# A change to a kernel

A Trainium2 kernel in Tile. Each change is traced through the code before it is run; then its result is given, and at the end why.

## The inputs

From the reference program:

~~~python
D_MODEL = 1024
BATCH = 1
SEQ = 256
DEPTH = 2
GRID_W = 64
CTX_LEN = 256
QBLOCK = 128
ROPE_THETA = 10000.0
NORM_EPS = 1e-6
N_MOD = 6
MIX_WIDTH = D_MODEL
HEAD_DIM = 64
GQA_HEADS = 8
GQA_KV_HEADS = 2
GQA_GROUP = GQA_HEADS // GQA_KV_HEADS
GQA_WIDTH = GQA_HEADS * HEAD_DIM
DIFF_HEADS = 4
DIFF_QK_DIM = HEAD_DIM // 2
DIFF_V_DIM = HEAD_DIM
DIFF_WIDTH = DIFF_HEADS * DIFF_V_DIM
MLA_HEADS = 4
MLA_Q_RANK = 192
MLA_KV_RANK = 128
MLA_NOPE_DIM = 64
MLA_ROPE_DIM = 32
MLA_V_DIM = 64
MLA_WIDTH = MLA_HEADS * MLA_V_DIM
IN_SPLITS = (GQA_HEADS * HEAD_DIM, GQA_KV_HEADS * HEAD_DIM, GQA_KV_HEADS * HEAD_DIM,
             DIFF_HEADS * 2 * DIFF_QK_DIM, DIFF_HEADS * 2 * DIFF_QK_DIM, DIFF_HEADS * DIFF_V_DIM,
             MLA_Q_RANK, MLA_KV_RANK, MLA_ROPE_DIM)
IN_WIDTH = sum(IN_SPLITS)
D_FF_DENSE = 2816
N_EXPERTS = 8
TOP_K = 2
D_FF_EXPERT = 1792
kernel_name = "hybrid_diffusion_prefix_block"
~~~

The reference program's inputs, by name, type and shape:

~~~text
x: float32 [1, 256, 1024]
c: float32 [1, 1024]
ctx: float32 [1, 256, 1024]
c_ctx: float32 [1024]
w_mod: float32 [2, 1024, 6144]
b_mod: float32 [2, 6144]
g_attn: float32 [2, 1024]
g_ffn: float32 [2, 1024]
w_in: float32 [2, 1024, 1888]
w_out: float32 [2, 1024, 1024]
gqa_gq: float32 [2, 64]
gqa_gk: float32 [2, 64]
diff_lq1: float32 [2, 32]
diff_lk1: float32 [2, 32]
diff_lq2: float32 [2, 32]
diff_lk2: float32 [2, 32]
diff_gsub: float32 [2, 64]
mla_gcq: float32 [2, 192]
mla_gckv: float32 [2, 128]
mla_wuq: float32 [2, 192, 384]
mla_wukv: float32 [2, 128, 512]
ffn_w_in: float32 [1, 1024, 5632]
ffn_w_out: float32 [1, 2816, 1024]
moe_router: float32 [1, 1024, 8]
moe_w_in: float32 [1, 8, 1024, 3584]
moe_w_out: float32 [1, 8, 1792, 1024]
g_final: float32 [1024]
~~~

## The kernel

This version passes the check below. Parts that the changes do not touch are left out, as marked.

~~~python
import math
from contextlib import ExitStack
import numpy as np
import concourse.bass as bass
import concourse.tile as tile
from concourse import mybir
F32 = mybir.dt.float32
F32R = mybir.dt.float32r
I32 = mybir.dt.int32
AF = mybir.ActivationFunctionType
ALU = mybir.AluOpType
AX = mybir.AxisListType
PSUM = bass.MemoryType.PSUM
P = 128
D = 1024
KC = D // P
NTOK = 512
SEQ = 256
GRID_W = 64
EPS = 1e-6
W_IN = 1888
FF = 2816
NE = 8
FE = 1792
C_ID = 0
C_TRI = 128
C_IOTA = 256
C_BLK = 384
C_SEL = C_BLK + 2
C_ROW = C_SEL + 6
C_ONE = C_ROW + 4
C_DOWN = C_ONE + 2
C_R64 = C_DOWN + NE
C_R32 = C_R64 + 2 * 2 * 64
C_END = C_R32 + 2 * 2 * 32
# ... lines 36 to 52 left out
    rows = (t // GRID_W).astype(np.float32)
# ... lines 54 to 65 left out
class Net:
    def __init__(self, tc, a, out):
        self.tc, self.nc, self.a, self.out = tc, tc.nc, a, out
        self.background = None
    def split(self, raw, hi, lo, scale=None):
        nc = self.nc
        if scale is None:
            nc.scalar.copy(out=hi, in_=raw)
            return nc.vector.tensor_tensor(out=lo, in0=raw, in1=hi.bitcast(F32), op=ALU.subtract)
        else:
            nc.scalar.activation(out=hi, in_=raw, func=AF.Copy, scale=scale)
            nc.vector.scalar_tensor_tensor(out=lo, in0=raw, scalar=scale, in1=hi.bitcast(F32),
                                           op0=ALU.mult, op1=ALU.subtract)
    def rstd(self, pool, ss, n):
        v = self.nc.vector
        m = ss.shape[1]
        y = pool.tile([P, 40], F32, tag="rsy", name="rsy")[:, 0:m]
        t = pool.tile([P, 40], F32, tag="rst", name="rst")[:, 0:m]
# ... lines 84 to 92 left out
    def mm3(self, out, ah, al, bh, bl, first, last):
        t = self.nc.tensor
        t.matmul(out, lhsT=ah, rhs=bh, start=first, stop=False)
        t.matmul(out, lhsT=ah, rhs=bl, start=False, stop=False)
        t.matmul(out, lhsT=al, rhs=bh, start=False, stop=last)
    def setup(self, sp):
        nc, a = self.nc, self.a
        cp = self.cp
        cc = sp.tile([16, P], F32, tag="cc", name="cc")
# ... lines 102 to 104 left out
        self.c = cp.tile([P, C_END], F32, tag="consts", name="consts")
        q.dma_start(self.c[:, 0:P], a["consts"][:, 0:P])
        self.ident = self.c[:, C_ID:C_ID + P]
        small = sp.tile([36, P], F32, tag="small", name="small")
# ... lines 109 to 113 left out
        bias = sp.tile([96, P], F32, tag="bias", name="bias")
        q.dma_start(bias, a["b_mod"].rearrange("l (k p) -> (l k) p", p=P))
        gcq = sp.tile([4, 96], F32, tag="gcq", name="gcq")
        q.dma_start(gcq, a["mla_gcq"].rearrange("l (k p) -> (l k) p", p=96))
        q.dma_start(self.c[:, P:C_END], a["consts"][:, P:C_END])
        self.cols = cp.tile([P, 148], F32, tag="cols", name="cols")
        self.sc = cp.tile([P, KC, 32], F32, tag="sc", name="sc")
        self.gcqc = cp.tile([96, 4], F32, tag="gcqc", name="gcqc")
        nc.gpsimd.memset(self.sc, 0.0)
        ps = self.ps.tile([P, 512], F32, tag="tr", name="ps_c")
# ... lines 124 to 126 left out
        ps = self.ps.tile([P, 512], F32, tag="tr", name="ps_small")
# ... lines 128 to 134 left out
    def setup_rows(self):
        nc, a = self.nc, self.a
        cp = self.cp
        q = nc.scalar
        self.gqk = cp.tile([P, 2, 2, 64], F32, tag="gqk", name="gqk")
        for j, n in enumerate(("gqa_gq", "gqa_gk")):
            q.dma_start(self.gqk[:, j], a[n].rearrange("l d -> (l d)")[None, :].to_broadcast([P, 128])
                        .rearrange("p (l d) -> p l d", l=2))
        self.bm = cp.tile([24, 512], F32, tag="bm", name="bm")
        q.dma_start(self.bm, a["b_mod"].rearrange("l (j n) -> (l j) n", n=512))
    def lambdas(self, sp):
        nc, cp, a = self.nc, self.cp, self.a
        lq = sp.tile([P, 4, 2, 32], F32, tag="lq", name="lq")
# ... lines 148 to 150 left out
        pr = sp.tile([P, 4, 32], F32, tag="lpr", name="lpr")
        nc.vector.tensor_tensor(out=pr[:, 0:2], in0=lq[:, 0], in1=lq[:, 1], op=ALU.mult)
        nc.vector.tensor_tensor(out=pr[:, 2:4], in0=lq[:, 2], in1=lq[:, 3], op=ALU.mult)
        ls = sp.tile([P, 4], F32, tag="lsum", name="lsum")
        nc.vector.tensor_reduce(out=ls, in_=pr, axis=AX.X, op=ALU.add)
        nc.scalar.activation(out=ls, in_=ls, func=AF.Exp)
        self.nlam = cp.tile([P, 2], F32, tag="nlam", name="nlam")
        self.gsub = cp.tile([P, 2], F32, tag="gsub", name="gsub")
# ... lines 159 to 163 left out
    def mod_gate(self, l, m):
# ... lines 165 to 167 left out
        acc = self.ps.tile([P, 512], F32, tag="mod", name=f"mod{l}{m}")
        for g in range(4):
            raw = self.rawp.tile([P, 2, D], F32, tag="raw", name=f"wm{l}{m}{g}")
# ... lines 171 to 179 left out
        self.gp[l, m] = cp.tile([P, 512], F32, tag=f"gp{m}", name=f"gp{l}{m}")
        nc.scalar.copy(out=self.gp[l, m], in_=acc)
    def product(self, acc, q, k, rhs, start, stop):
        self.nc.tensor.matmul(acc[32 * q:32 * q + 32, :], lhsT=self.sc[:, k, :], rhs=rhs, start=start, stop=stop,
                              tile_position=(0, 32 * q))
    def mod_half(self, l, m, half):
        nc, cp = self.nc, self.cp
        w = self.a["w_mod"][l].rearrange("(k p) n -> p k n", p=P)
        o = cp.tile([P, 4, 2], F32, tag=f"AB{m}{l}{half}", name=f"AB{l}{m}{half}")
        (self.B if m in (0, 3) else self.A)[l, m, half] = o
        acc = self.ps.tile([P, 512], F32, tag="mod" if self.modtag == "mod" or m else "pv", name=f"mod{l}{m}{half}")
        n0 = m * D + half * 512
        for g in range(2):
            raw = self.rawp.tile([P, 4, 512], F32, tag="raw", name=f"wm{l}{m}{half}{g}")
# ... lines 194 to 196 left out
        part = self.partp.tile([P, 512], F32, tag="part", name=f"part{l}{m}{half}")
        nc.scalar.copy(out=part, in_=acc)
        pc = self.ps.tile([P, 512], F32, tag=self.modtag, name=f"modc{l}{m}{half}")
# ... lines 200 to 202 left out
        def col(n):
            return self.cols[:, n + 4 * half:n + 4 * half + 4][:, :, None].to_broadcast([P, 4, 2])
# ... lines 205 to 208 left out
    def later_mods(self, jobs):
# ... lines 210 to 212 left out
        for m, half in jobs:
            ns = 1 if m > 1 else 2
            n0 = m * D + half * 512
            if m in (2, 5) and half == 0:
                gp = self.gp[l, m] = self.cp.tile([P, 512], F32, tag=f"gp{m}", name=f"gp{l}{m}")
# ... lines 218 to 221 left out
            acc = self.accp.tile([P, 2, 512], F32, tag="macc", name=f"macc{l}{m}{half}")
            left = 0
            for g in range(2):
                raw = self.rawp.tile([P, 4, 512], F32, tag="raw", name=f"wm{l}{m}{half}{g}")
# ... lines 226 to 239 left out
            ps = self.ps.tile([P, 512], F32, tag="mod", name=f"mod{l}{m}{half}")
# ... lines 241 to 252 left out
    def mod_columns(self, l, m, half, ps, rows):
        nc = self.nc
        o = self.cp.tile([P, 4, 2], F32, tag=f"AB{m}{l}{half}", name=f"AB{l}{m}{half}")
        (self.B if m in (0, 3) else self.A)[l, m, half] = o
        ns = rows // 64
        part = self.accp.tile([P, 256], F32, tag="part", name=f"part{l}{m}{half}")
        nc.scalar.copy(out=part[0:rows], in_=ps[0:rows, 0:256])
        pc = self.ps.tile([P, 512], F32, tag="mod", name=f"modc{l}{m}{half}")
# ... lines 261 to 265 left out
            def col(n):
                c0 = n + 4 * half + 2 * u
                return self.cols[:, c0:c0 + 2][:, :, None].to_broadcast([P, 2, ns])
# ... lines 269 to 272 left out
    def tick(self):
        if self.background:
            next(self.background, None)
    def shift_scale(self, l, m, k, st):
        half, j = k // 4, k % 4
        return self.A[l, m + 1, half][:, j, 1 - st:2 - st], self.B[l, m, half][:, j, 1 - st:2 - st]
    def gate_rows(self, pool, l, m, st, bank=None):
        nc = self.nc
        t = pool.tile([P, D], F32, tag="gate", name=f"gate{l}{m}{st}")
        if l:
            tv = t.rearrange("p (h u n) -> p h u n", h=2, u=2)
            for u in range(2):
                ps = self.ps.tile([P, 512], F32, tag=bank or BANKS["gate"], name=f"gr{l}{m}{st}{u}")
# ... lines 286 to 289 left out
        for half in range(2):
            ps = self.ps.tile([P, 512], F32, tag=bank or BANKS["gate"], name=f"gr{l}{m}{st}{half}")
# ... lines 292 to 295 left out
    def norms(self, pool, xs, name):
        nc = self.nc
        ss = pool.tile([P, len(xs)], F32, tag="nss", name=f"ss{name}")
        out = []
        for i, x in enumerate(xs):
            xn = pool.tile([P, D], F32, tag="xn", name=f"xn{name}{i}")
# ... lines 302 to 308 left out
    def norm_t(self, pre, xs, l, m, st, hh, hl, xn=None, ks=range(KC)):
# ... lines 310 to 312 left out
        for k0 in ks[::2]:
            ps = self.ps.tile([P, 512], F32, tag="tr", name=f"nt{n}{k0}")
            h = pre.tile([P, 512], F32, tag="hmod", name=f"hm{n}{k0}")
            for u in range(2):
# ... lines 317 to 320 left out
                A, B = self.shift_scale(l, m, k, st)
# ... lines 322 to 326 left out
    def h_wide(self, pool, name):
        out = []
        for t in ("hh", "hl"):
            x = pool.tile([P, KC, 256], F32R, tag=t, name=f"{t}{name}")
            out.append([x[:, k] for k in range(KC)])
        return out
    def h_tiles(self, pool, name):
        return [[pool.tile([P, 256], F32R, tag=f"{t}{k}", name=f"{t}{name}{k}") for k in range(KC)] for t in ("hh", "hl")]
    def project(self, l, h, c0, n, cs, dest):
# ... lines 336 to 339 left out
        wh, wl = [None] * KC, [None] * KC
        for k0 in range(0, KC, step):
            raw = self.rawp.tile([P, step, n], F32, tag="raw", name=f"wi{l}{c0}{cs[0]}{k0}")
            nc.sync.dma_start(raw, w[:, k0:k0 + step, c0:c0 + n])
            for j in range(0, step, half):
                th = self.wp.tile([P, half, n], F32R, tag="wh", name=f"wih{l}{c0}{cs[0]}{k0}{j}")
                tl = self.wp.tile([P, half, n], F32R, tag="wl", name=f"wil{l}{c0}{cs[0]}{k0}{j}")
# ... lines 347 to 349 left out
        for pair in (cs[i:i + 2] for i in range(0, len(cs), 2)):
            pss = [self.ps.tile([P, 512], F32, tag="mm", name=f"pj{l}{c0}{c}") for c in pair]
# ... lines 352 to 359 left out
    def rope(self, out, x, ct, st, heads, dim, t, tmp):
        v = self.nc.vector
        cb = ct[:, None, :].to_broadcast([P, heads, dim])
        sb = st[:, None, :].to_broadcast([P, heads, dim]).rearrange("p h (i two) -> p h i two", two=2)
        xs = x.rearrange("p h (i two) -> p h i two", two=2)
        ts = tmp.rearrange("p h (i two) -> p h i two", two=2)
        for j in range(2):
            v.tensor_tensor(out=ts[:, :, :, j], in0=xs[:, :, :, 1 - j], in1=sb[:, :, :, j], op=ALU.mult)
        v.tensor_tensor(out=t, in0=x, in1=cb, op=ALU.mult)
        v.tensor_tensor(out=out, in0=t, in1=tmp, op=ALU.add)
    def rope32(self, x, c, heads, name):
        t = self.pp.tile([P, 640], F32, tag="t2", name=f"r2{name}")[:, 0:32 * heads].rearrange("p (h d) -> p h d", d=32)
        tmp = self.pp.tile([P, 640], F32, tag="t1", name=f"r1{name}")[:, 0:32 * heads].rearrange("p (h d) -> p h d", d=32)
        ct = self.c[:, C_R32 + (c - 2) * 32:C_R32 + (c - 1) * 32]
        st = self.c[:, C_R32 + c * 32:C_R32 + (c + 1) * 32]
        self.rope(x, x, ct, st, heads, 32, t, tmp)
    def nat(self, kind, c, n):
        t = self.natp[c].tile([P, n], F32, tag=f"{kind}{c}", name=f"{kind}{self.l}{c}")
        self.n[kind, c] = t
        return t
    def gqa_kv(self, h, cs):
        for c in cs:
            self.nat("gkv", c, 256)
        self.project(self.l, h, 512, 256, cs, lambda c: [(0, 256, self.n["gkv", c])])
    def gqa_q(self, h, cs):
        for c in cs:
            self.nat("gq", c, 512)
        self.project(self.l, h, 0, 512, cs, lambda c: [(0, 512, self.n["gq", c])])
    def gqa_tables(self):
        nc = self.nc
        tab = self.pp.tile([P, 2, 2, 2, 64], F32, tag="tabg", name=f"tabg{self.l}", bufs=1)
# ... lines 391 to 401 left out
    def gqa_prep(self, cs, with_q, tab):
        nc, l = self.nc, self.l
        nh = 10 if with_q else 2
        ss = self.pp.tile([P, 20], F32, tag="gss", name=f"gss{l}{cs[0]}")
        for i, c in enumerate(cs):
            sq = self.pp.tile([P, 640], F32, tag="t1", name=f"gsq{l}{c}").rearrange("p (h d) -> p h d", d=64)
# ... lines 408 to 414 left out
        for i, c in enumerate(cs):
            for j, (kind, f, e) in enumerate((("gq", 0, nh - 2), ("gkv", nh - 2, nh))):
# ... lines 417 to 420 left out
                t = self.pp.tile([P, 640], F32, tag="t2", name=f"gt{l}{c}{j}")[:, 0:64 * n].rearrange("p (h d) -> p h d", d=64)
                if c >= 2:
                    tmp = self.pp.tile([P, 640], F32, tag="t1", name=f"gtm{l}{c}{j}")[:, 0:64 * n].rearrange("p (h d) -> p h d", d=64)
# ... lines 424 to 433 left out
    def diff_kv(self, h, cs):
        for c in cs:
            self.nat("dkv", c, 512)
        self.project(self.l, h, 1024, 512, cs, lambda c: [(0, 512, self.n["dkv", c])])
    def diff_q(self, h, cs):
        for c in cs:
            self.nat("dq", c, 256)
        self.project(self.l, h, 768, 256, cs, lambda c: [(0, 256, self.n["dq", c])])
    def diff_prep(self, cs):
        if cs[0] < 2:
            return
        for c in cs:
            self.rope32(self.n["dq", c].rearrange("p (h d) -> p h d", d=32), c, 8, f"dq{self.l}{c}")
            self.rope32(self.n["dkv", c][:, 0:256].rearrange("p (h d) -> p h d", d=32), c, 8, f"dk{self.l}{c}")
    def mla_weights(self, with_q):
        nc, l, a = self.nc, self.l, self.a
        uqh = uql = None
        if with_q:
            wuq = self.rawp.tile([P, 2, 384], F32, tag="raw", name=f"wuq{l}")
            nc.sync.dma_start(wuq[0:96], a["mla_wuq"][l].rearrange("(k p) n -> p k n", p=96))
            uqh = self.wp.tile([P, 2, 384], F32R, tag="wh", name=f"uqh{l}")
            uql = self.wp.tile([P, 2, 384], F32R, tag="wl", name=f"uql{l}")
            for k in range(2):
                self.split(wuq[0:96, k], uqh[0:96, k], uql[0:96, k], scale=self.gcqc[:, 2 * l + k:2 * l + k + 1])
        wukv = self.rawp.tile([P, 512], F32, tag="raw", name=f"wukv{l}")
        nc.sync.dma_start(wukv, a["mla_wukv"][l])
        ukh = self.wp.tile([P, 512], F32R, tag="wh", name=f"ukh{l}")
        ukl = self.wp.tile([P, 512], F32R, tag="wl", name=f"ukl{l}")
        self.split(wukv, ukh, ukl, scale=self.cols[:, 48 + l:49 + l])
        self.up = uqh, uql, ukh, ukl
    def mla_low(self, h, cs, with_q):
        for c in cs:
            self.n["mr", c] = self.pp.tile([P, 352], F32, tag=f"mr{c % 2 if self.l else c}", name=f"mr{self.l}{c}", bufs=1)
        f = 0 if with_q else 192
        self.project(self.l, h, 1536 + f, 352 - f, cs, lambda c: [(0, 352 - f, self.n["mr", c][:, f:352])])
    def mla_prep(self, cs, with_q):
# ... lines 470 to 472 left out
        for w, c0, n in ((0, 0, 192), (1, 192, 128)):
            if w == 0 and not with_q:
                continue
            ss = self.pp.tile([P, 2], F32, tag="mss", name=f"mss{l}{cs[0]}{w}")
            for i, c in enumerate(cs):
                x = self.n["mr", c][:, c0:c0 + n]
                t = self.pp.tile([P, 640], F32, tag="t1", name=f"msq{l}{c}{w}")
# ... lines 480 to 489 left out
        for i, c in enumerate(cs):
            sl = slice(i * P, (i + 1) * P)
            kr = self.n["mr", c][:, 320:352]
            if c >= 2:
                self.rope32(kr[:, None, :], c, 1, f"mk{l}{c}")
            ps = self.ps.tile([P, 512], F32, tag=BANKS["up", l], name=f"mkv{l}{c}")
            self.mm3(ps, ckh[:, sl], ckl[:, sl], ukh, ukl, True, True)
            pv = ps.rearrange("p (h d) -> p h d", d=128)
            kv = self.nat("mkv", c, 640)
            kn = kv[:, 0:384].rearrange("p (h d) -> p h d", d=96)
            nc.scalar.copy(out=kn[:, :, 0:64], in_=pv[:, :, 0:64])
            nc.scalar.copy(out=kv[:, 384:640].rearrange("p (h d) -> p h d", d=64), in_=pv[:, :, 64:128])
            nc.gpsimd.tensor_copy(out=kn[:, :, 64:96], in_=kr[:, None, :].to_broadcast([P, 4, 32]))
            if not with_q:
                continue
            ps = self.ps.tile([P, 512], F32, tag=BANKS["up", l], name=f"mq{l}{c}")
            for k in range(2):
                self.mm3(ps[:, 0:384], cq[k][0][0:96, sl], cq[k][1][0:96, sl], uqh[0:96, k], uql[0:96, k], k == 0, k == 1)
            q = self.nat("mq", c, 384)
            nc.scalar.copy(out=q, in_=ps[:, 0:384])
            if c >= 2:
                self.rope32(q.rearrange("p (h d) -> p h d", d=96)[:, :, 64:96], c, 4, f"mq{l}{c}")
    def operand(self, name, pool, tag, src, cs, width, scale=None):
        n = len(cs) * P
        ps = self.ps.tile([P, 512], F32, tag="tr", name=name)
        for i, c in enumerate(cs):
            self.nc.tensor.transpose(ps[0:width, i * P:(i + 1) * P], src(c), self.ident)
        h = pool.tile([P, n], F32R, tag=tag, name=name + "h")
        lo = pool.tile([P, n], F32R, tag=tag, name=name + "l")
        self.split(ps[0:width, 0:n], h[0:width], lo[0:width], scale=scale)
        return h, lo
    def score_fn(self, q, k, r0, n):
        rows = slice(r0, r0 + n)
        def sf(s, qi):
            sl = slice(qi * P, (qi + 1) * P)
            self.mm3(s, q[0][rows, sl], q[1][rows, sl], k[0][rows], k[1][rows], True, True)
        return sf
    def transposed(self, name, src, cs):
        ps = self.ps.tile([P, 512], F32, tag="tr", name=name)
        for i, c in enumerate(cs):
            self.nc.tensor.transpose(ps[:, i * P:(i + 1) * P], src(c), self.ident)
        return ps[:, 0:len(cs) * P]
    def gqa_keys(self, name, src, cs):
        nc = self.nc
        ps = self.transposed(name, src, cs)
        n = len(cs) * P
        hi = self.ap_.tile([P, 2, n], F32R, tag="kg", name=name + "h", bufs=1)
        lo = self.ap_.tile([P, n], F32R, tag="k2k", name=name + "l")
        for u in range(2):
            own = slice(64 * u, 64 * u + 64)
            nc.scalar.copy(out=hi[own, u], in_=ps[own])
            nc.vector.tensor_tensor(out=lo[own], in0=ps[own], in1=hi[own, u].bitcast(F32), op=ALU.subtract)
            nc.scalar.copy(out=hi[64 - 64 * u:128 - 64 * u, u], in_=ps[own])
        return hi, lo
    def gqa_queries(self, name, src, cs, scale):
        nc = self.nc
        ps = self.transposed(name, src, cs)
        q = self.ap_.tile([P, 2, len(cs) * P], F32R, tag="qg", name=name)
        for u in range(2):
            own = slice(64 * u, 64 * u + 64)
            nc.scalar.activation(out=q[own, u], in_=ps[own], func=AF.Copy, scale=scale)
            nc.vector.scalar_tensor_tensor(out=q[64 - 64 * u:128 - 64 * u, u], in0=ps[own], scalar=scale,
                                           in1=q[own, u].bitcast(F32), op0=ALU.mult, op1=ALU.subtract)
        return q
    def gqa_scores(self, q, k, u):
        own = slice(64 * u, 64 * u + 64)
        def sf(s, qi):
            sl = slice(qi * P, (qi + 1) * P)
            self.nc.tensor.matmul(s, lhsT=q[:, u, sl], rhs=k[0][:, u], start=True, stop=False)
            self.nc.tensor.matmul(s, lhsT=q[own, u, sl], rhs=k[1][own], start=False, stop=True)
        return sf
    def pairs(self, qcs, kcs):
        n, l = self.n, self.l
        g = {}
        def gqa(i):
            kv = i // 2
            if "k" not in g:
                g["k"] = self.gqa_keys(f"gk{l}", lambda c: n["gkv", c][:, 0:128], kcs)
            fns = []
            for u in range(2):
                j = (2 * i + u) % 4
                if j not in g:
                    g[j] = self.gqa_queries(f"gq{l}{j}", lambda c: n["gq", c][:, P * j:P * j + P], qcs, 64 ** -0.5)
                fns.append([self.gqa_scores(g[j], g["k"], kv)])
            v = [n["gkv", c][:, 128 + 64 * kv:192 + 64 * kv] for c in kcs]
            return fns, (v, v), None
        def diff(i):
            k = self.operand(f"dk{l}{i}", self.ap_, "k2k", lambda c: n["dkv", c][:, P * i:P * i + P], kcs, P)
            q = self.operand(f"dq{l}{i}", self.ap_, "q1k", lambda c: n["dq", c][:, P * i:P * i + P], qcs, P, 32 ** -0.5)
            fns = [[self.score_fn(q, k, 64 * u + 32 * j, 32) for j in range(2)] for u in range(2)]
            v = [[n["dkv", c][:, 256 + P * i + 64 * u:320 + P * i + 64 * u] for c in kcs] for u in range(2)]
            return fns, v, self.nlam[:, l:l + 1]
        def mla(i):
            fns = []
            for h in (2 * i, 2 * i + 1):
                k = self.operand(f"mk{l}{h}", self.ap_, "k2k", lambda c: n["mkv", c][:, 96 * h:96 * h + 96], kcs, 96)
                q = self.operand(f"mq{l}{h}", self.ap_, "q1k", lambda c: n["mq", c][:, 96 * h:96 * h + 96], qcs, 96, 96 ** -0.5)
                fns.append([self.score_fn(q, k, 0, 96)])
            v = [[n["mkv", c][:, 384 + P * i + 64 * u:448 + P * i + 64 * u] for c in kcs] for u in range(2)]
            return fns, v, None
        return [lambda i=i: gqa(i) for i in range(4)] + [lambda i=i: diff(i) for i in range(2)] + [lambda i=i: mla(i) for i in range(2)]
    def pair_steps(self, pairs, st, nk, oT):
        ready = {}
        def operands(i):
            ready[i] = pairs[i]()
        def attend(i):
            fns, v, comb = ready.pop(i)
            self.attend_pair(f"{self.l}{st}{i}", fns, nk, v, comb,
                             self.finish_diff if comb is not None else self.finish_plain, oT[i])
        steps = {f"O{i}": lambda i=i: operands(i) for i in range(8)}
        steps.update({f"A{i}": lambda i=i: attend(i) for i in range(8)})
        steps["E"] = self.finish_late
        return steps
    @staticmethod
    def follow(plan, steps):
        for step in plan.split():
            steps[step]()
    def attend_pair(self, name, score_fns, nk, vs, comb, finish, o):
# ... lines 608 to 611 left out
        acc = self.ps.tile([P, 512], F32, tag="pv", name=f"pv{name}")
        sums = self.ap_.tile([P, 2, 2], F32, tag="sm", name=f"sm{name}") if plain else None
        both = []
        for hi in range(2):
            pt = self.ap_.tile([P, nk, 256], F32, tag="pt", name=f"pt{name}{hi}")
            for q0 in range(0, 2, per):
                ps_ = []
                for si, sf in enumerate(score_fns[hi]):
                    nm = f"{name}{hi}{q0}{si}"
                    s = self.ps.tile([P, 512], F32, tag="s", name=f"s{nm}")
                    st = self.ap_.tile([P, 4], F32, tag="st", name=f"st{nm}")
                    p = self.ap_.tile([P, 512], F32, tag="p", name=f"p{nm}")
                    for u in range(per):
                        sf(s[:, u * nkeys:(u + 1) * nkeys], q0 + u)
                    nc.vector.tensor_reduce(out=st[:, 0:per], in_=s.rearrange("p (u k) -> p u k", u=per), axis=AX.X,
                                            op=ALU.max, negate=True)
                    for u in range(per):
                        o_ = slice(u * nkeys, (u + 1) * nkeys)
                        total = sums[:, q0 + u, hi:hi + 1] if plain else st[:, 2 + u:3 + u]
                        nc.scalar.activation(out=p[:, o_], in_=s[:, o_], func=AF.Exp, bias=st[:, u:u + 1], scale=1.0,
# ... lines 632 to 648 left out
                tp = self.ps.tile([P, 512], F32, tag="tr", name=f"tp{name}{hi}{q0}")
# ... lines 650 to 659 left out
        if plain:
            r = self.ap_.tile([P, 2, 2, 64], F32, tag="rb", name=f"r{name}")
# ... lines 662 to 671 left out
    def finish_late(self):
        if self.late:
            self.late()
        self.late = None
    def finish_plain(self, name, o, acc):
        f = self.ap_.tile([P, 256], F32, tag="rb", name=f"rb{name}")
        self.nc.scalar.copy(out=f, in_=acc[:, 256:512])
        self.nc.vector.tensor_tensor(out=o, in0=acc[:, 0:256], in1=f, op=ALU.mult)
    def finish_diff(self, n, out, acc):
        nc = self.nc
        o = self.ap_.tile([P, 256], F32, tag="do", name=f"do{n}")
        sq = self.ap_.tile([P, 256], F32, tag="dsq", name=f"dsq{n}")
        nc.scalar.copy(out=o, in_=acc[:, 0:256])
        nc.gpsimd.tensor_tensor(out=sq, in0=o, in1=o, op=ALU.mult)
        return lambda: self.norm_heads(n, out, o, sq)
    def norm_heads(self, n, out, o, sq):
        nc = self.nc
        ss_ps = self.ps.tile([P, 512], F32, tag="tr", name=f"dss{n}")
# ... lines 690 to 692 left out
        ss = self.ap_.tile([P, 4], F32, tag="dss", name=f"dsc{n}")
        nc.vector.tensor_copy(ss, ss_ps[:, 0:4])
        r = self.rstd(self.ap_, ss, 64)
        rb = self.ap_.tile([P, 4, 64], F32, tag="dsq", name=f"drb{n}")
        nc.vector.tensor_copy(rb, r[:, :, None].to_broadcast([P, 4, 64]))
        rps = self.ps.tile([P, 512], F32, tag="tr", name=f"drs{n}")
# ... lines 699 to 702 left out
    def out_project(self, l, st, wop, oT, resid, parts, hp=None, wp=None):
# ... lines 704 to 707 left out
        for ks in parts:
# ... lines 709 to 711 left out
            for k0 in ks[::2]:
                raw = self.rawp.tile([P, 2, D], F32, tag="raw", name=f"wo{l}{st}{k0}")
                nc.sync.dma_start(raw, w[:, k0:k0 + 2])
                for k in (k0, k0 + 1):
                    wh[k] = (wp or self.wp).tile([P, D], F32R, tag="wh", name=f"woh{l}{st}{k}")
                    wl[k] = (wp or self.wp).tile([P, D], F32R, tag="wl", name=f"wol{l}{st}{k}")
                    self.split(raw[:, k - k0], wh[k], wl[k])
            for i in range(2):
                sl = slice(i * P, (i + 1) * P)
                for half in range(2):
                    o = slice(half * 512, half * 512 + 512)
                    ps = self.ps.tile([P, 512], F32, tag=BANKS["out", l, st], name=f"op{l}{st}{ks[0]}{i}{half}")
# ... lines 724 to 726 left out
    def gated(self, pool, x, ps, gate, name, soon=False):
        t = pool.tile([P, 512], F32, tag="ot", name=f"ot{name}", bufs=2)
        self.nc.vector.tensor_tensor(out=t, in0=ps, in1=gate, op=ALU.mult)
        (self.nc.vector if soon else self.nc.gpsimd).tensor_tensor(out=x, in0=x, in1=t, op=ALU.add)
    def ffn_group(self, g, streams, fp, rawp, utags, ytags, ys=None, last=True):
# ... lines 732 to 736 left out
        for j in range(2):
            raw = rawp.tile([P, 4, 2, 256], F32, tag="raw", name=f"fi{n}{j}")
# ... lines 739 to 741 left out
        rawo = rawp.tile([P, 2, D], F32, tag="raw", name=f"fo{n}")
# ... lines 743 to 745 left out
        for f in range(2):
            wh, wl = [], []
            for j in range(2):
                th = self.wp.tile([P, 4, 2, P], F32R, tag="wh", name=f"fwh{n}{f}{j}")
                tl = self.wp.tile([P, 4, 2, P], F32R, tag="wl", name=f"fwl{n}{f}{j}")
# ... lines 751 to 754 left out
            for st, sp, (hh, hl), _, _ in streams:
                p = self.ps.tile([P, 512], F32, tag=utags[un % len(utags)], name=f"fp{n}{f}{st}")
# ... lines 757 to 761 left out
                s = sp.tile([P, 256], F32, tag="fs", name=f"fs{n}{f}{st}", bufs=2)
                nc.scalar.activation(out=s, in_=p[:, 0:256], func=AF.Silu)
                nc.vector.tensor_tensor(out=s, in0=s, in1=p[:, 256:512], op=ALU.mult)
                h = sp.tile([P, 256], F32R, tag="fhh", name=f"fhh{n}{f}{st}", bufs=4)
                lo = sp.tile([P, 256], F32R, tag="fhl", name=f"fhl{n}{f}{st}", bufs=4)
# ... lines 767 to 769 left out
        for f in range(2):
            wh = self.wp.tile([P, D], F32R, tag="wh", name=f"foh{n}{f}")
            wl = self.wp.tile([P, D], F32R, tag="wl", name=f"fol{n}{f}")
# ... lines 773 to 776 left out
        for st, sp, _, gate, resid in streams:
            for c in range(2):
                sl = slice(c * P, (c + 1) * P)
                for half in range(2):
# ... lines 781 to 783 left out
                    else:
                        p, first = self.ps.tile([P, 512], F32, tag=ytags[yn % len(ytags)], name=f"y{name}"), True
# ... lines 786 to 794 left out
    def router_terms(self, l):
        nc, cp = self.nc, self.cp
        room = cp.tile([P, 2 * KC + 1, NE], F32, tag="gqk", name="router")
        router, self.rs, self.lb = room[:, 0:KC], room[:, KC:2 * KC], room[:, 2 * KC]
        nc.scalar.dma_start(router, self.a["moe_router"][0].rearrange("(k p) e -> p k e", p=P))
        ps = self.ps.tile([P, 512], F32, tag=BANKS["lb"], name="lgps")
        for k in range(KC):
            A, B = self.shift_scale(l, 3, k, 1)
            nc.vector.tensor_scalar(out=self.rs[:, k], in0=router[:, k], scalar1=A, scalar2=None, op0=ALU.mult)
            nc.tensor.matmul(ps[:, 0:8], lhsT=B.to_broadcast([P, P]), rhs=router[:, k], start=(k == 0), stop=(k == KC - 1))
        nc.vector.tensor_copy(self.lb, ps[:, 0:8])
    def route(self, l, mp, rp, resid):
# ... lines 807 to 809 left out
        lg_ps = self.ps.tile([P, 512], F32, tag="mm", name="lgps2")
        ss = rp.tile([P, 2], F32, tag="nss", name="ssr")
        for i, x in enumerate(resid):
            sq = rp.tile([P, D], F32, tag="xn", name=f"xnr{i}")
# ... lines 814 to 817 left out
            for k0 in (0, 4):
                ps = self.ps.tile([P, 512], F32, tag="tr", name=f"rt{i}{k0}")
                for k in range(4):
                    nc.tensor.transpose(ps[:, k * P:(k + 1) * P], x[:, (k0 + k) * P:(k0 + k + 1) * P], self.ident)
                t = rp.tile([P, 512], F32, tag="rh", name=f"rh{i}{k0}", bufs=4)
# ... lines 823 to 827 left out
        self.xnh, self.xnl = ([mp.tile([P, D], F32R, tag=f"xn{t}{i}", name=f"xn{t}{i}") for i in range(2)] for t in "hl")
        xn = rp.tile([P, D], F32, tag="xn", name="xnm")
# ... lines 830 to 834 left out
        def t(shape, p=rp):
            n[0] += 1
            return p.tile([P] + shape, F32, tag=f"rt{n[0]}", name=f"rtile{n[0]}")
        def b8(x):
            return x[:, :, None].to_broadcast([P, 2, NE])
# ... lines 840 to 859 left out
        both = t([3, NE], mp)
        v.memset(both[:, 0], 0.0)
        v.tensor_tensor(out=both[:, 1:3], in0=sel[0], in1=sel[1], op=ALU.add)
        ps = self.ps.tile([P, 512], F32, tag="mm", name="posps")
# ... lines 864 to 870 left out
        self.pos = mp.tile([P, 2, NE], F32, tag="pos", name="pos")
# ... lines 872 to 875 left out
        def gates():
# ... lines 877 to 882 left out
            self.gates = mp.tile([P, 2, NE], F32, tag="gates", name="gates")
# ... lines 884 to 887 left out
            ps = self.ps.tile([P, 512], F32, tag="tr", name="mostps")
# ... lines 889 to 892 left out
            self.most = mp.tile([P, 1], I32, tag="most", name="most")
# ... lines 894 to 896 left out
    def expert_weights(self, pool):
        self.xw, self.turn, self.early = pool, 0, {}
    def early_weights(self):
        self.raws = [(self.rawp, "raw")]
        for k in range(BUFS["early"]["n"]):
            self.early[k] = self.weights_in(0, 0, k, "b0", True)
        self.turn = 0
    def load(self, shape, src, name):
        p, tag = self.raws[self.turn % len(self.raws)]
        self.turn += 1
        raw = p.tile(shape, F32, tag=tag, name=name)
        self.nc.sync.dma_start(raw, src)
        return raw
    def weights_in(self, e, half, k, b, parts=False):
        w = self.a["moe_w_in"][0][e].rearrange("(k p) (g f) -> p k g f", p=P, g=2)
        raw = self.load([P, 2, 896], w[:, k, :, 896 * half:896 * half + 896], f"wi{b}{e}{half}{k}")
        wh = self.xw.tile([P, 2, 896], F32R, tag="wh", name=f"wih{b}{e}{half}{k}")
        wl = self.xw.tile([P, 2, 896], F32R, tag="wl", name=f"wil{b}{e}{half}{k}")
# ... lines 915 to 922 left out
    def experts(self, l, mp, xp, block, acc, resid, first):
# ... lines 924 to 927 left out
        if block:
            pos = xp.tile([P, 2, NE], F32, tag="pos2", name="pos2")
            nc.vector.tensor_scalar(out=pos, in0=self.pos, scalar1=-float(P * block), scalar2=None, op0=ALU.add)
        disp, dts = {}, {}
        def dispatch(e0):
            for i in range(2):
                disp[i] = xp.tile([P, 2, P], F32R, tag=f"disp{i}", name=f"disp{b}{i}{e0}", bufs=2)
                last = nc.vector.tensor_tensor(out=disp[i], in0=iota, op=ALU.is_equal,
                                               in1=pos[:, i, e0:e0 + 2][:, :, None].to_broadcast([P, 2, P]))
            return last.ins
        def transposed_dispatch(e0):
            dt = xp.tile([P, 2, 256], F32R, tag="dispT", name=f"dispT{b}{e0}", bufs=2)
            ps = self.ps.tile([P, 512], F32, tag="tr", name=f"dT{b}{e0}")
# ... lines 941 to 944 left out
            ps = self.ps.tile([P, 512], F32, tag="tr", name=f"gs{b}{e0}")
# ... lines 946 to 949 left out
            gsl = xp.tile([P, 2], F32, tag="gsl", name=f"gsl{b}{e0}", bufs=2)
# ... lines 951 to 954 left out
        def gather(e0):
            dispatched = dispatch(e0)
            tiles = {(e, s): xp.tile([P, KC, P], F32R, tag=f"xe{s}", name=f"xe{b}{e}{s}", bufs=3)
                     for e in (e0, e0 + 1) for s in "hl"}
            for k0 in range(0, KC, 2):
                ps = self.ps.tile([P, 512], F32, tag="tr", name=f"ga{b}{e0}{k0}")
                tmp = xp.tile([P, 512], F32, tag="xtmp", name=f"xt{b}{e0}{k0}", bufs=1)
                for u in range(2):
# ... lines 963 to 967 left out
                    A, B = self.shift_scale(l, 3, k, 1)
# ... lines 969 to 980 left out
        def up(e, half):
            banks = [[self.ps.tile([P, 512], F32, tag=tag, name=f"gu{b}{e}{half}{tag}{j}") for j in range(2)] for tag in ("mm", "s")]
# ... lines 983 to 993 left out
            hn = xp.tile([P, 896], F32, tag="hn", name=f"hn{b}{e}{half}", bufs=1)
# ... lines 995 to 998 left out
            hh = xp.tile([P, 7, P], F32R, tag="hth", name=f"hth{b}{e}{half}", bufs=2)
            hl = xp.tile([P, 7, P], F32R, tag="htl", name=f"htl{b}{e}{half}", bufs=2)
            for f0, nf in ((0, 4), (4, 3)):
                ps = self.ps.tile([P, 512], F32, tag="tr", name=f"ht{b}{e}{half}{f0}")
# ... lines 1003 to 1006 left out
        def down(e, half):
            w = wo[e].rearrange("(f p) n -> p f n", p=P)
            if half == 0:
                ys[e] = [self.ps.tile([P, 512], F32, tag=t, name=f"y{b}{e}{t}") for t in ("pv", "mod")]
# ... lines 1011 to 1013 left out
            for f0 in range(0, 7, 2):
                nf = min(2, 7 - f0)
                raw = self.load([P, nf, D], w[:, 7 * half + f0:7 * half + f0 + nf], f"wo{b}{e}{half}{f0}")
                wh = self.xw.tile([P, nf, D], F32R, tag="wh", name=f"woh{b}{e}{half}{f0}")
                wl = self.xw.tile([P, nf, D], F32R, tag="wl", name=f"wol{b}{e}{half}{f0}")
# ... lines 1019 to 1031 left out
            yh = xp.tile([P, D], F32R, tag="yh", name=f"yh{b}{e}")
            yl = xp.tile([P, D], F32R, tag="yl", name=f"yl{b}{e}")
            dt, gsl = dts.pop(e)
            for o in range(2):
                sl = slice(512 * o, 512 * o + 512)
                if last:
                    yg = xp.tile([P, 512], F32, tag=("xtmp", "hn")[o], name=f"yg{b}{e}{o}", bufs=1)
# ... lines 1039 to 1046 left out
            for o in range(2):
                for i in range(2):
                    sl = slice(512 * o, 512 * o + 512)
                    ps = self.ps.tile([P, 512], F32, tag="mm" if last and o else "tr", name=f"sc{b}{e}{i}{o}")
# ... lines 1051 to 1081 left out
    def run(self):
        tc, nc = self.tc, self.nc
        CTX, LAT = 0, 1
        with ExitStack() as top:
            def pool(stack, name, bufs=1, side="left"):
                return stack.enter_context(tc.tile_pool(name=name, bufs=bufs, side=side, reuse_waits="tile"))
            self.cp = pool(top, "consts")
            self.rawp = pool(top, "raw", bufs=RAW_BUFS)
            real = top.enter_context(tc.tile_pool(name="psum", bufs=2, space=PSUM))
            class Banks:
                def tile(_, shape, dt, tag, name):
                    return real.tile(shape, dt, tag=tag, name=name, bufs=1 if tag in ("pv", "mod") else 2)
            self.ps = Banks()
            def tokens(p, st, eng):
                src = self.a["x" if st == LAT else "ctx"]
                out = []
                for c in range(2):
                    x = p.tile([P, D], F32, tag=f"x{st}{c}", name=f"x{st}{c}", bufs=1)
                    eng.dma_start(x, src[0, c * P:(c + 1) * P, :])
                    out.append(x)
                return out
# ... lines 1103 to 1105 left out
            def o_tiles(name):
                t = [mix.tile([P, 4, 256], F32, tag=f"oT{i}", name=f"oT{name}{i}") for i in range(2)]
                return [t[k // 4][:, k % 4] for k in range(KC)]
# ... lines 1109 to 1117 left out
            for st in range(2):
                h.append([[hp.tile([P, 256], F32R, tag=f"{t}{st}{k}", name=f"{t}0{st}{k}") for k in range(KC)] for t in ("hh", "hl")])
# ... lines 1120 to 1136 left out
            def more():
                if todo:
                    job = todo.pop(0)
                    (self.mod_gate if len(job) == 2 else self.mod_half)(*job)
            both = ((0, 1), (2, 3))
            everyone = (0, 1, 2, 3)
            with ExitStack() as s:
# ... lines 1144 to 1146 left out
                class Nat:
                    def __init__(_, c):
                        _.c = c
                    def tile(_, shape, dt, tag, name):
                        p = natq if _.c < 2 and tag[:2] in ("gq", "dq", "mq") else natk
                        return p.tile(shape, dt, tag=tag, name=name)
# ... lines 1153 to 1176 left out
            class NormC:
                def tile(_, shape, dt, tag, name):
                    if tag == "xn":
                        return self.wp.tile(shape, dt, tag="wh", name=name)
                    return fp.tile(shape, dt, tag={"hmod": "ot"}.get(tag, tag), name=name, bufs=2 if tag == "hmod" else None)
            class NormX:
                def tile(_, shape, dt, tag, name):
                    if tag == "xn":
                        return fx.tile(shape, dt, tag=tag, name=name, bufs=2)
                    return fp.tile(shape, dt, tag={"hmod": "ot"}.get(tag, tag), name=name, bufs=2 if tag == "hmod" else None)
            def norm_ffn(p, st, tiles):
                hs = self.h_tiles(p, f"f{st}")
                self.norm_t(tiles, resid[st], 0, 3, st, *hs)
                return st, p, hs, self.gate_rows(p, 0, 5, st), resid[st]
# ... lines 1191 to 1202 left out
                def context_group():
                    self.ffn_group(len(done), fctx, fp, self.rawp, utags, ytags)
                    done.append(1)
# ... lines 1206 to 1212 left out
            with ExitStack() as s:
# ... lines 1214 to 1217 left out
                class Both:
                    def tile(_, shape, dt, tag, name, bufs=None):
                        return (fp if tag == "ot" else fx).tile(shape, dt, tag=tag, name=name, bufs=bufs)
# ... lines 1221 to 1224 left out
                def turn(kind):
                    groups[kind] += 1
                    return groups[kind] - 1
                def context_alone():
                    g = turn("F")
                    self.ffn_group(g, fctx, fp, self.rawp, utags, ("s", "s", "pv", "mod"), ys["F"], g == alone - 1)
                def raws():
                    wox.close()
                    rawf.append(pool(s, "rawf", bufs=3, side="right"))
                    self.accp = pool(s, "macc", side="right")
                def vectors():
                    self.background = self.later_mods([(1, 1), (0, 1), (2, 0), (2, 1), (4, 0), (3, 0), (4, 1), (3, 1), (5, 0), (5, 1)])
                def latent_alone():
                    g = turn("L")
                    self.ffn_group(g, flat, fp, rawf[0], utags, ytags, ys["L"], g == alone - 1)
                def norm_context():
                    hc.extend(self.h_wide(hp, "1c"))
                    self.norm_t(NormX(), resid[CTX], 1, 0, CTX, *hc)
# ... lines 1243 to 1265 left out
            class Rooms:
                turn = 0
                def tile(_, shape, dt, tag, name, bufs=None):
                    if tag == "q1k":
                        if not _.turn:
                            _.ring = [natk.tile([P, KC, 256], F32R, tag=t, name=f"ring{t}") for t in ("hh", "hl")]
                        _.turn += 1
                        return _.ring[_.turn // KC % 2][:, _.turn % KC]
                    return rooms.get(tag, at1).tile(shape, dt, tag=tag, name=name, bufs=bufs)
# ... lines 1275 to 1278 left out
            class NormL:
                def tile(_, shape, dt, tag, name):
                    if tag == "xn":
                        return rcp.tile(shape, dt, tag=f"x0{name[-1]}", name=name, bufs=1)
                    return pp.tile(shape, dt, tag=tag, name=name)
            pp = self.pp
            xn = self.norms(NormL(), resid[LAT], "1x")
            def norm_lat():
                h[LAT] = self.h_wide(natk, "1x")
                self.norm_t(NormL(), None, 1, 0, LAT, *h[LAT], xn=xn)
            steps = self.pair_steps(self.pairs(lat, everyone), LAT, 4, oT)
            late = ExitStack()
            def widen():
                rstack.close()
                wop = pool(late, "wo1")
                rooms["k2k"] = self.limits(pool(attn, "at1x", bufs=2), BUFS["wide"])
                def project_out():
                    attn.close()
                    self.router_terms(1)
                    self.expert_weights(pool(top, "xw", bufs=XW_BUFS, side="right"))
                    self.out_project(1, LAT, wop, oT, resid[LAT], ((0, 1, 2, 3), (4, 5), (6, 7)), hp)
                    self.early_weights()
                steps["w"] = project_out
            steps.update({
                "M": more,
                "gkc": lambda: self.gqa_kv(h, both[CTX]),
                "gkl": lambda: self.gqa_kv(h, lat),
                "gka": lambda: self.gqa_kv(h, everyone),
                "gql": lambda: self.gqa_q(h, lat),
                "dkc": lambda: self.diff_kv(h, both[CTX]),
                "dkl": lambda: self.diff_kv(h, lat),
                "dka": lambda: self.diff_kv(h, everyone),
                "dql": lambda: self.diff_q(h, lat),
                "mkc": lambda: self.mla_low(h, both[CTX], False),
                "mkl": lambda: self.mla_low(h, lat, True),
                "gc": lambda: self.gqa_prep(both[CTX], False, tab),
                "gl": lambda: self.gqa_prep(lat, True, tab),
                "mc": lambda: self.mla_prep(both[CTX], False),
                "ml": lambda: self.mla_prep(lat, True),
                "dl": lambda: self.diff_prep(lat),
                "nl": norm_lat,
                "wide": widen,
            })
            self.follow(PLAN_1, steps)
# ... lines 1323 to 1325 left out
            with ExitStack() as s:
                mp = pool(s, "moe")
                acc = [mix.tile([P, D], F32, tag=f"oT{i}", name=f"macc{i}") for i in range(2)]
# ... lines 1329 to 1331 left out
                with ExitStack() as s2:
                    self.experts(1, mp, pool(s2, "exp"), 0, acc, resid[LAT], True)
                gf = mix.tile([P, D], F32, tag="oT0", name="gf")
                nc.sync.dma_start(gf, self.a["g_final"][None, :].to_broadcast([P, D]))
                over = nc.values_load(self.most[0:1, 0:1], min_val=0, max_val=SEQ)
                with tc.If(over > P):
                    with ExitStack() as s2:
                        self.experts(1, mp, pool(s2, "exp2"), 1, acc, resid[LAT], False)
                fin = pool(s, "fin", bufs=2)
                halves = (slice(0, 512), slice(512, D))
                ss = fin.tile([P, 2, 2], F32, tag="nss", name="ssfin")
                out = [fin.tile([P, D], F32, tag="xn", name=f"xnfin{i}") for i in range(2)]
# ... lines 1344 to 1350 left out
                sums = fin.tile([P, 2], F32, tag="nst", name="sums")
# ... lines 1352 to 1361 left out
    def limits(pool, sizes, names={}):
        class Limited:
            def tile(_, shape, dt, tag, name, bufs=None):
                tag = names.get(tag, tag)
                return pool.tile(shape, dt, tag=tag, name=name, bufs=bufs or sizes.get(tag))
        return Limited()
RAW_BUFS = 4
W_BUFS = 4
XW_BUFS = 4
BANKS = {'lb': 'tr', 'gate': 'mm', ('up', 0): 'tr', ('up', 1): 's', ('out', 0, 0): 'mm', ('out', 0, 1): 's', ('out', 1, 1): 'mm'}
BUFS = {'ctx': {'k2k': 9, 'q1k': 8, 'qg': 4, 'p': 3, 'pt': 2, 'st': 10, 'do': 1, 'dsq': 1, 'rb': 2},
        'lat': {'k2k': 9, 'q1k': 6, 'qg': 5, 'p': 3, 'pt': 3, 'st': 11, 'do': 1, 'dsq': 2, 'rb': 1},
        'lat1': {'k2k': 1, 'qg': 4, 'p': 4, 'pt': 2, 'st': 7, 'do': 1, 'dsq': 2, 'rb': 2},
        'wide': {'k2k': 10},
        'early': {'n': 1}}
ACT_FROM = {(0, 2): 0, (0, 4): 0, (1, 4): 0}
COPY_ACT = {(0, 2): (0, 1, 0, 1), (0, 4): (1, 1, 1, 0), (1, 4): (1, 1, 1, 0)}
PLAN_C = ("gk lam gq mk gc O2 O0 O1 A0 O3 mc O7 A1 M ml O6 M A2 M dk A3 A6 dq O4 M A4 O5 gl A7 dl A5 M M E")
PLAN_X = ("O4 wc O0 O3 A0 O2 nc A2 O1 A4 M O6 O5 A5 M A3 F M A1 O7 F A6 A7 E F")
PLAN_F = ("w raw F n F V J J J J J J c L L L L L")
PLAN_1 = ("dkc nl gkc gql mkc gkl mkl gc mc gl O0 dkl A0 ml dql O1 dl wide O3 A1 O2 O6 A2 O5 O4 O7 A3 "
          "A4 A5 A6 A7 E w")
_INS = ["x", "c", "ctx", "c_ctx", "w_mod", "b_mod", "g_attn", "g_ffn", "w_in", "w_out", "gqa_gq", "gqa_gk",
        "diff_lq1", "diff_lk1", "diff_lq2", "diff_lk2", "diff_gsub", "mla_gcq", "mla_gckv", "mla_wuq", "mla_wukv",
        "ffn_w_in", "ffn_w_out", "moe_router", "moe_w_in", "moe_w_out", "g_final"]
def kernel(**inputs):
    import concourse.bacc as bacc
    from concourse.bass_utils import run_bass_kernel_spmd
    nc = bacc.Bacc("TRN2", target_bir_lowering=False, num_devices=1, dynamic_dma_scratch_size=1024)
    arrays, aps = {}, {}
    given = {n: np.ascontiguousarray(inputs[n]) for n in _INS}
    given["consts"] = shape_constants()
    for name, x in given.items():
        arrays[f"in_{name}_dram"] = x
        aps[name] = nc.dram_tensor(f"in_{name}_dram", x.shape, mybir.dt.from_np(x.dtype), kind="ExternalInput").ap()
    out = nc.dram_tensor("out_0_dram", (1, SEQ, D), F32, kind="ExternalOutput").ap()
# ... lines 1398 to 1402 left out
~~~

## The check

Each version is built for the chip and then run in the instruction-level simulator with its race detector on. The run must end, and the outputs must be finite and agree with the reference within bounds. A version can fail by a data race, a semaphore race, a deadlock, NaN or inf, wrong values, a read of memory that it has not written, or a refusal by the build. The simulator fills memory that was never written with NaN and refuses most reads of bytes that still belong to an earlier tile. Tile gives a tile its slot at its first write; tiles of one tag take their slots in the order in which the code first writes them, while other ready work may be reordered; a deadlock over slots is found when the kernel is built.

## Change 1, to the kernel above

~~~diff
--- before.py
+++ after.py
@@ -533,13 +533,14 @@
         nc = self.nc
         ps = self.transposed(name, src, cs)
         n = len(cs) * P
-        hi = self.ap_.tile([P, 2, n], F32R, tag="kg", name=name + "h", bufs=1)
-        lo = self.ap_.tile([P, n], F32R, tag="k2k", name=name + "l")
+        both = self.ap_.tile([P, 4, n], F32R, tag="kg", name=name, bufs=1)
+        hi, lo = both[:, 0:2], both[:, 2:4]
         for u in range(2):
-            own = slice(64 * u, 64 * u + 64)
+            own, other = slice(64 * u, 64 * u + 64), slice(64 - 64 * u, 128 - 64 * u)
             nc.scalar.copy(out=hi[own, u], in_=ps[own])
-            nc.vector.tensor_tensor(out=lo[own], in0=ps[own], in1=hi[own, u].bitcast(F32), op=ALU.subtract)
-            nc.scalar.copy(out=hi[64 - 64 * u:128 - 64 * u, u], in_=ps[own])
+            nc.scalar.copy(out=hi[other, u], in_=ps[own])
+            for rows in (own, other):
+                nc.vector.tensor_tensor(out=lo[rows, u], in0=ps[own], in1=hi[own, u].bitcast(F32), op=ALU.subtract)
         return hi, lo
     def gqa_queries(self, name, src, cs, scale):
         nc = self.nc
@@ -552,11 +553,10 @@
                                            in1=q[own, u].bitcast(F32), op0=ALU.mult, op1=ALU.subtract)
         return q
     def gqa_scores(self, q, k, u):
-        own = slice(64 * u, 64 * u + 64)
         def sf(s, qi):
             sl = slice(qi * P, (qi + 1) * P)
             self.nc.tensor.matmul(s, lhsT=q[:, u, sl], rhs=k[0][:, u], start=True, stop=False)
-            self.nc.tensor.matmul(s, lhsT=q[own, u, sl], rhs=k[1][own], start=False, stop=True)
+            self.nc.tensor.matmul(s, lhsT=q[:, u, sl], rhs=k[1][:, u], start=False, stop=True)
         return sf
     def pairs(self, qcs, kcs):
         n, l = self.n, self.l
@@ -1369,10 +1369,10 @@
 W_BUFS = 4
 XW_BUFS = 4
 BANKS = {'lb': 'tr', 'gate': 'mm', ('up', 0): 'tr', ('up', 1): 's', ('out', 0, 0): 'mm', ('out', 0, 1): 's', ('out', 1, 1): 'mm'}
-BUFS = {'ctx': {'k2k': 9, 'q1k': 8, 'qg': 4, 'p': 3, 'pt': 2, 'st': 10, 'do': 1, 'dsq': 1, 'rb': 2},
-        'lat': {'k2k': 9, 'q1k': 6, 'qg': 5, 'p': 3, 'pt': 3, 'st': 11, 'do': 1, 'dsq': 2, 'rb': 1},
-        'lat1': {'k2k': 1, 'qg': 4, 'p': 4, 'pt': 2, 'st': 7, 'do': 1, 'dsq': 2, 'rb': 2},
-        'wide': {'k2k': 10},
+BUFS = {'ctx': {'k2k': 8, 'q1k': 8, 'qg': 4, 'p': 3, 'pt': 2, 'st': 10, 'do': 1, 'dsq': 1, 'rb': 2},
+        'lat': {'k2k': 8, 'q1k': 6, 'qg': 5, 'p': 3, 'pt': 3, 'st': 11, 'do': 1, 'dsq': 2, 'rb': 1},
+        'lat1': {'qg': 4, 'p': 4, 'pt': 2, 'st': 7, 'do': 1, 'dsq': 1, 'rb': 1},
+        'wide': {'k2k': 9},
         'early': {'n': 1}}
 ACT_FROM = {(0, 2): 0, (0, 4): 0, (1, 4): 0}
 COPY_ACT = {(0, 2): (0, 1, 0, 1), (0, 4): (1, 1, 1, 0), (1, 4): (1, 1, 1, 0)}
~~~

### Trace

1. Hunks in order.
   - `gqa_keys`: one tile `both` of `[P, 4, n]` in tag "kg" (`bufs=1`) replaces "kg" `[P, 2, n]` plus one "k2k" tile. `lo` now has an index `u` and is filled on both partition halves.
   - `gqa_scores`: the second matmul contracts over all 128 rows.
   - `BUFS`: k2k goes 9→8 (ctx), 9→8 (lat), dropped from lat1, and 10→9 (wide). In lat1, dsq goes 2→1 and rb 2→1.

2. Arithmetic. For u=0, `q[0:64, 0]` is the high part of the query and `q[64:128, 0]` its low part. `hi[:, 0]` is the high key on both halves. The first matmul therefore gives qh·kh + ql·kh. The second used to give qh·kl and now gives qh·kl + ql·kl, with `lo[:, 0]` equal to kl on both halves. u=1 mirrors this. The values become slightly more exact.

3. Are all bytes written before they are read? `hi` is planes 0–1 and `lo` planes 2–3. `own` and `other` together cover 0:128, and u runs over 0 and 1, so all four planes are full. In the subtraction, `in1=hi[own, u]` was written by the first copy of the same trip. That closes it.

4. Operand legality. The subtraction for `rows = other` reads `ps[own]` from PSUM and `hi[own, u]` from SBUF, and writes 64 other partitions. It has one PSUM input and one SBUF input, so the Trainium skill's VectorE hang for two SBUF inputs in different quadrants does not apply. `gqa_queries` writes across halves in the same form. The output is a 4-byte dtype in SBUF.

5. Space. With 4 key chunks, n=512: "kg" grows from 4 to 8 KiB, and a k2k slot is 2 KiB.
   - lat1: +4 −2 (k2k) −1 (dsq) −1 (rb) = 0.
   - lat: +4 −2 = +2 KiB.
   - ctx, if n=256: +2 −1 = +1 KiB.
   - wide: −2 KiB.
   The total cannot be formed from the printed pools.

6. k2k in ctx, 8 slots. A diff pair takes 2 (high and low); an mla pair takes 2 heads × 2 = 4; gqa now takes none. In `PLAN_C`: O7 4, O6 8, A6 back to 4, O4 6, A4 4, O5 6. The peak is 8 and it fits.

7. k2k in lat, 8 slots. In `PLAN_X`: O4 2, A4 0, O6 4, O5 6, A5 4, O7 8. It fits.

8. k2k in layer 1. Before "wide" only O0 and O1 run, both gqa, so dropping k2k from lat1 leaves no user there. After "wide", `rooms["k2k"]` has 9 slots. `PLAN_1` continues `O3 A1 O2 O6 A2 O5 O4 O7 A3 A4 A5 A6 A7`: O6 4, O5 6, O4 8, then O7 wants 4 more with nothing released, since A6, A5 and A4 all stand after O7. The old `gk` low tile lived in the at1 pool, not this one, so the removed slot was not freed by the change. Is being short harmless, as it was with 10?

9. With 10 slots: O7's first head takes slots 9 and 10. Its second head's `mk` PSUM tile waits, holding one of the two "tr" banks (`bufs=1 if tag in ("pv", "mod") else 2`). The second head's `mq` tile uses the other bank, splits into the q1k ring and releases it. A3 and A4 then go on through that one bank, until A4 releases O4's keys. It moves.

10. With 9 slots: the first head's high key takes slot 9. In `split`, `hi` is copied, but `lo`, a second k2k tile, has no slot. Its subtraction is the other reader of `ps[0:width, 0:n]`, so the first head's `mk` PSUM tile keeps a "tr" bank. The first head's `mq` tile passes through the second bank: q1k comes from `_.ring`, 16 views, of which 4+2+2+4 = 12 are used, so it has room. The second head's `mk` tile then takes that second bank; its high key stands behind the blocked low tile in tag order. Both "tr" banks are held.

11. Next in "tr" order is the second head's `mq` tile, which has no bank. Every later "tr" tile follows it, including `tp = self.ps.tile([P, 512], F32, tag="tr", ...)` of A3 and A4. Can a k2k slot still come free without `tp`? Keys are read by score matmuls only, so A4's scores might run ahead.

12. A3 and A4 up to that point. With 512 keys and 512-column `s` and `p` tiles, each takes one query chunk. A3 writes 2 halves × 2 chunks = 4 "p" tiles, which is all of lat1's `'p': 4`. The printed code puts the transpose bank `tp` after the exponentials, so these p tiles wait for a "tr" bank. A4 needs 2 halves × 2 chunks × 2 score functions = 8 "s" tiles with 2 banks. Its exponentials need "p" slots that A3 holds, so at most 2 of the 8 are computed. O4's key tile serves both halves (`score_fn(q, k, 64 * u + 32 * j, 32)`), so it is not released. A5 and A6 stand further behind on the same tags. The lines of `attend_pair` between the exponential and `tp` are left out; the tag order in the printed lines is enough for the cycle.

13. The cycle: O7's low key waits for a k2k slot; that slot waits for A4's remaining scores; these wait for "p" slots; "p" waits for A3's `tp`; `tp` waits for the second head's `mq` tile; that tile waits for a "tr" bank held by O7's first `mk` tile, whose last reader is the low key's subtraction. Reordering does not break it, because first writes within each tag keep code order.

14. Remaining places. In lat1, `rb` with 1 slot serialises plain pairs. `dsq` with 1 slot depends on when `late` runs inside `attend_pair`, in lines left out, so it stays open. The removed dependency on the `gk` low tile loses no wait, as `both` carries its own.

15. Weighing. The key arithmetic, operand forms and written bytes all hold. The fault is the `'wide': {'k2k': 9}` entry, which by the tag orders in steps 10–13 closes a slot cycle on every schedule. It is met when the kernel is built, before any value is computed. The forecast is a deadlock over slots, with lat's 2 KiB of growth a lesser risk of refusal.

Verdict before the run: it deadlocks (chance of passing: 8 in 100).

### Result

The version deadlocked.

~~~text
DeadlockException: Deadlock detected!
Tile wib0005_10252 (needed by I-10253, InstDMACopy from kernel.py::908) is waiting for a slot of tag 'hh' of pool 'h1' (bufs=1); all of that tag's slots are held by hho11_9713.
Tile wib0006_10270 (needed by I-10271, InstDMACopy from kernel.py::908) is waiting for a slot of tag 'hl' of pool 'h1' (bufs=1); all of that tag's slots are held by hlo11_9714.
Tile op11010_9775 (needed by I-9776, InstMatmult from kernel.py::95) is waiting for a slot of tag 'mm' of pool 'psum' (bufs=2); all of that tag's slots are held by op11000_9743, op11001_9759.
Tile woh114_9813 (needed by I-9815, InstTensorCopy from kernel.py::73) is waiting for a slot of tag 'wh' of pool 'w' (bufs=4); all of that tag's slots are held by woh110_9725, woh111_9729, woh112_9735, woh113_9739.
Tile wib0002_10132 (needed by I-10133, InstDMACopy from kernel.py::908) is waiting for a slot of tag 'raw' of pool 'raw' (bufs=4); all of that tag's slots are held by wib0000_9915, wib0001_10120, wo114_9811, wo116_9865.
Tile mk12l_9138 (needed by I-9140, InstTensorTensor from kernel.py::74) is waiting for a slot of tag 'k2k' of pool 'at1x' (bufs=9); all of that tag's slots are held by dk10h_9123, dk10l_9124, dk11h_9109, dk11l_9110, mk10h_9007, mk10l_9008, mk11h_9023, mk11l_9024, mk12h_9137.
Tile mq13_9155 (needed by I-9156, InstMatmult from kernel.py::516) is waiting for a slot of tag 'tr' of pool 'psum' (bufs=2); all of that tag's slots are held by mk12_9132, mk13_9146.
Tile p114000_9236 (needed by I-9241, InstActivation from kernel.py::631) is waiting for a slot of tag 'p' of pool 'at1' (bufs=4); all of that tag's slots are held by p113000_9165, p113010_9178, p113100_9192, p113110_9205.
Tile s114010_9261 (needed by I-9264, InstMatmult from kernel.py::95) is waiting for a slot of tag 's' of pool 'psum' (bufs=2); all of that tag's slots are held by s114000_9234, s114001_9243.
[cut]
~~~

## Trying a fix

Steps 10 to 13 found this fault. `mk12l_9138` wants a slot of `at1x`, whose 9 end with `mk12h_9137`; `mq13_9155` wants a "tr" bank, held by `mk12_9132` and `mk13_9146`; `p114000_9236` meets A3's four p tiles. The message is cut. A tenth slot supplies `mk12l`.

~~~diff
--- before.py
+++ after.py
@@ -1373,5 +1373,5 @@
         'lat': {'k2k': 8, 'q1k': 6, 'qg': 5, 'p': 3, 'pt': 3, 'st': 11, 'do': 1, 'dsq': 2, 'rb': 1},
         'lat1': {'qg': 4, 'p': 4, 'pt': 2, 'st': 7, 'do': 1, 'dsq': 1, 'rb': 1},
-        'wide': {'k2k': 9},
+        'wide': {'k2k': 10},
         'early': {'n': 1}}
 ACT_FROM = {(0, 2): 0, (0, 4): 0, (1, 4): 0}
~~~

With 10 slots `mk12l` is written and `mk12` gives back its bank, so A3 and A4 proceed beside the waiting `mk13`. The pool `at1x` returns to its passing size, and lat1's total is unchanged by step 5's sum. lat already runs `rb` at 1 and ctx `dsq` at 1. What remains is lat's 2 KiB growth and the left-out place of `late`; both look minor. Chance of passing: 90 in 100.

The patched version passed the check.

The run confirms that a tenth slot ends the deadlock; the patched version was not run on a chip. It cures the fault for the check and keeps the new key tile and the trimmed entries of 'ctx', 'lat' and 'lat1'. It gives up the 2 KiB that 'wide' had saved. The pass settles lat's growth and the place of `late` for the check, though neither was tested alone. By steps 6 and 7, 8 slots suffice in ctx and lat, so no other place needs mending.

## Why change 1 failed

The rule that decides the case is Tile's: tiles of one tag are first written in code order, so a tile without a slot holds back every later tile of its tag, whatever else is ready. Before the change the tenth slot of `at1x` protected these lines. O7's first head then had both its key tiles, so only its second head could wait, and one "tr" bank stayed free for the steps that release keys.

On a chip. The build stops while the instructions are being ordered, so no program exists and nothing reaches a chip.

The trace in hindsight. The forecast was right. Step 10 decided it, on the count of step 8, and steps 11 to 13 closed the cycle.

Step 12 took the place of `tp` after the exponentials from the printed lines of `attend_pair`, with the lines between left out; the full "p" tag in the message fits that. Step 14 left `dsq` with one slot open, and step 15 left lat's 2 KiB. The patched version keeps `'dsq': 1`, `'rb': 1` and the larger "kg", so its pass settles both for the check.

To carry over. When a change trims a ring because one user left it, replay the step plan for that pool alone and count the slots held before each release. Check whether the departed tile was ever in that pool, and whether a split tile left without a slot pins a PSUM bank that the releasing step needs.
